# A change to a kernel

A Trainium2 kernel in raw Bass. Each change is traced through the code before it is run; then its result is given, and at the end why.

## The inputs

From the reference program:

~~~python
D_MODEL = 1024
BATCH = 1
SEQ = 2048
DEPTH = 1
CHUNK = 64
HEAD_DIM = 64
SB_WIDTH = D_MODEL // 2
N_SB_HEADS = SB_WIDTH // HEAD_DIM
POOL_WINDOWS = (2, 4, 8, 16)
N_POOL_GROUPS = len(POOL_WINDOWS)
POOL_WIDTH = D_MODEL // 2
POOL_GROUP_DIM = POOL_WIDTH // N_POOL_GROUPS
N_BRANCHES = 2
MIX_PROJ_WIDTH = 3 * SB_WIDTH + POOL_WIDTH + N_BRANCHES * D_MODEL
Q_BLOCK = 128
N_EXPERT_GROUPS = 4
EXPERTS_PER_GROUP = 8
N_EXPERTS = N_EXPERT_GROUPS * EXPERTS_PER_GROUP
TOP_K_INNER = 2
D_EXPERT = D_MODEL // 2
MOE_BLOCK = 256
N_MOD = 6
EPS = 1e-6
kernel_name = 'hybrid_stickbreak_pool_hmoe_block'
_drawn_inputs = setup_inputs
def setup_inputs(seed: int = 0) -> dict:
    key = jax.random.key(seed)
    ks = jax.random.split(key, 20)
    f32 = jnp.float32
    def nrm(k, shape, scale):
        return jax.random.normal(k, shape, f32) * scale
    L = DEPTH
    return {
        'x': nrm(ks[0], (BATCH, SEQ, D_MODEL), 1.0),
        'c': nrm(ks[1], (BATCH, D_MODEL), 1.0),
        'norm1_g': 1.0 + nrm(ks[2], (L, D_MODEL), 0.05),
        'norm2_g': 1.0 + nrm(ks[3], (L, D_MODEL), 0.05),
        'w_ada': nrm(ks[4], (L, D_MODEL, N_MOD * D_MODEL), 0.5 * D_MODEL ** -0.5),
        'b_ada': nrm(ks[5], (L, N_MOD * D_MODEL), 0.01),
        'w_in': nrm(ks[6], (L, D_MODEL, MIX_PROJ_WIDTH), D_MODEL ** -0.5),
        'pool_w': nrm(ks[7], (L, N_POOL_GROUPS, POOL_GROUP_DIM, POOL_GROUP_DIM), POOL_GROUP_DIM ** -0.5),
        'pool_scale': 1.0 + nrm(ks[8], (L, POOL_WIDTH), 0.1),
        'w_branch_sb': nrm(ks[9], (L, SB_WIDTH, D_MODEL), SB_WIDTH ** -0.5),
        'w_branch_pool': nrm(ks[10], (L, POOL_WIDTH, D_MODEL), POOL_WIDTH ** -0.5),
        'w_out': nrm(ks[11], (L, D_MODEL, D_MODEL), D_MODEL ** -0.5),
        'w_route_group': nrm(ks[12], (L, D_MODEL, N_EXPERT_GROUPS), D_MODEL ** -0.5),
        'b_route_group': nrm(ks[13], (L, N_EXPERT_GROUPS), 0.01),
        'w_route_expert': nrm(ks[14], (L, N_EXPERT_GROUPS, D_MODEL, EXPERTS_PER_GROUP), D_MODEL ** -0.5),
        'b_route_expert': nrm(ks[15], (L, N_EXPERT_GROUPS, EXPERTS_PER_GROUP), 0.01),
        'w_exp_gate': nrm(ks[16], (L, N_EXPERTS, D_MODEL, D_EXPERT), D_MODEL ** -0.5),
        'w_exp_up': nrm(ks[17], (L, N_EXPERTS, D_MODEL, D_EXPERT), D_MODEL ** -0.5),
        'w_exp_down': nrm(ks[18], (L, N_EXPERTS, D_EXPERT, D_MODEL), D_EXPERT ** -0.5),
        'norm_f_g': 1.0 + nrm(ks[19], (D_MODEL,), 0.05),
    }
def setup_inputs(seed=0):
    import zlib
    import numpy as np
    out = dict(_drawn_inputs(seed))
    spreads = {}
    factors = {'norm1_g': 4.256,
     'norm2_g': 3.151,
     'b_ada': 4.518,
     'pool_scale': 3.355,
     'b_route_group': 8.0,
     'b_route_expert': 8.0}
    for name, (base, spread) in spreads.items():
        noise = np.random.default_rng([zlib.crc32(name.encode()), seed]).standard_normal(out[name].shape)
        drawn = base * np.exp(spread * noise) if base else spread * noise
        out[name] = __import__('jax').numpy.asarray(drawn.astype(out[name].dtype))
    for name, factor in factors.items():
        out[name] = (out[name] * factor).astype(out[name].dtype)
    return out
~~~

## The kernel

This version passes the check below. Parts that the changes do not touch are left out, as marked.

~~~python
from contextlib import ExitStack
import concourse.bass as bass
from concourse import mybir
ALU = mybir.AluOpType
ACT = mybir.ActivationFunctionType
AX_X = mybir.AxisListType.X
F32 = mybir.dt.float32
I32 = mybir.dt.int32
U32 = mybir.dt.uint32
F32R = mybir.dt.float32r
ds = bass.ds
P = 128
SEQ, D = 2048, 1024
KD = D // P
TILES = SEQ // P
BANK = 512
HD = 64
SBW = D // 2
PAIRS = SBW // P
POOLW = D // 2
# ... lines 21 to 24 left out
EG, EPG = 4, 8
NE = EG * EPG
F = D // 2
KF = F // P
BLOCKS = 2 * SEQ // P + NE
SLOTS = (BLOCKS + 1) * P
K_OFF, V_OFF, P_OFF, GS_OFF, GP_OFF = SBW, 2 * SBW, 3 * SBW, 3 * SBW + POOLW, 3 * SBW + POOLW + D
# ... lines 32 to 35 left out
    def sb(self, name, shape, dt=F32):
        return self.stack.enter_context(self.nc.sbuf_tensor(f"{self.tag}_{name}", shape, dt))
    def ps(self, name, shape, dt=F32):
        return self.stack.enter_context(self.nc.psum_tensor(f"{self.tag}_{name}", shape, dt))
    def sem(self, name):
        handle = self.stack.enter_context(self.nc.semaphore(f"{self.tag}_{name}"))
        self.numbers.append(handle.num)
        return handle
# ... lines 44 to 51 left out
        def _(pool):
            pool.sem_clear(range(first, end))
def constants_phase(nc, const):
    with ExitStack() as stack:
        s = Scope(nc, stack, "cst")
        filled, cut, ints, floats = s.sem("filled"), s.sem("cut"), s.sem("ints"), s.sem("floats")
        iota_i = s.sb("iota_i", [P, 64], I32)
        block = stack.enter_context(nc.Block())
# ... lines 60 to 81 stand in the diff
                               compare_op=ALU.is_gt, fill=1.0, base=0, pattern=[[1, P]],
                               channel_multiplier=-1).then_inc(cut, 1)
            pool.iota(iota_i[:], [[1, 64]], base=0, channel_multiplier=0).then_inc(ints, 1)
# ... lines 85 to 91 stand in the diff
    with ExitStack() as stack:
        s = Scope(nc, stack, "ada")
        w = s.sb("w", [P, SLOTS_W, KD, BANK])
        c_col, c_sig, c_act = s.sb("c_col", [P, KD]), s.sb("c_sig", [P, KD]), s.sb("c_act", [P, KD])
        c_wide = s.sb("c_wide", [P, KD, P])
        ones = s.sb("ones", [P, P])
        g = s.sb("g", [P, 2, D])
        out = s.ps("out", [P, SLOTS_W, BANK])
        w_loaded = s.sems("w_loaded", SLOTS_W)
# ... lines 101 to 104 left out
        block = stack.enter_context(nc.Block())
        @block.sync
        def _(sp):
            sp.dma_start(c_col[:], ins["c"][0].rearrange("(p k) -> p k", k=KD)).then_inc(c_loaded, 16)
            sp.dma_start(mod1[:], ins["b_ada"][0:1, 0:2 * D].partition_broadcast(P)).then_inc(b_loaded, 16)
            sp.dma_start(mod2[:], ins["b_ada"][0:1, 2 * D:5 * D].partition_broadcast(P)).then_inc(b_loaded, 16)
            sp.dma_start(gate2[:], ins["b_ada"][0:1, 5 * D:].partition_broadcast(P)).then_inc(b_loaded, 16)
            with sp.Fori(0, N // SLOTS_W) as i:
                for u in range(SLOTS_W):
                    sp.wait_ge(product_done, i * SLOTS_W + u + 1)
                    sp.dma_start(w[:, u], w_ada[:, :, ds(i * (SLOTS_W * BANK) + u * BANK, BANK)]).then_inc(w_loaded[u], 16)
        @block.scalar
        def _(act):
            act.dma_start(g[:, 0], ins["norm1_g"][0:1].partition_broadcast(P)).then_inc(g_loaded, 16)
            act.dma_start(g[:, 1], ins["norm2_g"][0:1].partition_broadcast(P)).then_inc(g_loaded, 16)
            act.wait_ge(c_loaded, 16)
            act.activation(c_sig[:], c_col[:], ACT.Sigmoid).then_inc(sig_done, 1)
        @block.tensor
        def _(pe):
            pe.sem_inc(product_done, SLOTS_W)
            pe.wait_ge(wide_done, KD)
            with pe.Fori(0, N // SLOTS_W) as i:
                for u in range(SLOTS_W):
                    pe.wait_ge(w_loaded[u], i * 16 + 16)
                    pe.wait_ge(added, i * SLOTS_W + u + 1)
                    for k in range(KD):
                        mm = pe.matmul(out[:, u], c_wide[:, k], w[:, u, k], start=(k == 0), stop=(k == KD - 1))
                    mm.then_inc(product_done, 1)
        @block.vector
        def _(dve):
            dve.sem_inc(added, SLOTS_W)
            dve.memset(ones[:], 1.0).then_inc(ones_set, 1)
# ... lines 137 to 140 left out
            for k in range(KD):
                dve.tensor_scalar(c_wide[:, k], ones[:], c_act[:, k:k + 1], None, ALU.mult).then_inc(wide_done, 1)
            dve.wait_ge(b_loaded, 48)
            for n in range(N):
                dve.wait_ge(product_done, SLOTS_W + n + 1)
                out_row, at = (mod1, 0) if n * BANK < 2 * D else (mod2, 2 * D) if n * BANK < 5 * D else (gate2, 5 * D)
                part = out_row[:, n * BANK - at:(n + 1) * BANK - at]
                dve.tensor_tensor(part, part, out[:, n % SLOTS_W], ALU.add).then_inc(added, 1)
            dve.wait_ge(added, SLOTS_W + N)
            dve.wait_ge(g_loaded, 32)
            for j, scale in enumerate((mod1[:, D:2 * D], mod2[:, 2 * D:3 * D])):
                dve.scalar_tensor_tensor(scale, scale, 1.0, g[:, j], ALU.add, ALU.mult).then_inc(act_done, 1)
            dve.wait_ge(act_done, 3)
def norm1_phase(nc, ins, const, mod1, hT):
    with ExitStack() as stack:
# ... lines 156 to 159 left out
        turned = s.ps("turned", [P, 2, KD * P])
# ... lines 161 to 165 left out
        block = stack.enter_context(nc.Block())
        @block.sync
        def _(sp):
            with sp.Fori(0, TILES // 2) as i:
                for u in range(2):
                    sp.wait_ge(scaled, 2 * i + u + 1)
                    sp.dma_start(x[:, u], ins["x"][0, ds(i * (2 * P) + u * P, P), :]).then_inc(x_loaded[u], 16)
        @block.scalar
        def _(act):
# ... lines 175 to 180 left out
            def evacuate(i, u):
                act.wait_ge(turn_done, 2 * i + (u + 3))
                act.copy(hT[:, :, ds(i * (2 * P) + u * P, P)], turned[:, u].rearrange("p (k t) -> p k t", k=KD)).then_inc(hT_done, 1)
            act.sem_inc(hT_done, 2)
# ... lines 185 to 195 left out
        def _(dve):
            dve.sem_inc(scaled, 2)
            with dve.Fori(0, TILES // 2) as i:
                for u in range(2):
                    dve.wait_ge(rms_done, 2 * i + u + 1)
                    dve.reciprocal(rstd[:, u:u + 1], rms[:, u:u + 1]).then_inc(rstd_done, 1)
                    dve.wait_ge(rstd_done, 2 * i + u + 1)
                    dve.wait_ge(turn_done, 2 * i + u + 1)
                    dve.scalar_tensor_tensor(h[:, u], x[:, u], rstd[:, u:u + 1], scale, ALU.mult, ALU.mult).then_inc(scaled, 1)
                    dve.wait_ge(scaled, 2 * i + (u + 3))
                    dve.tensor_tensor(h[:, u], h[:, u], shift, ALU.add).then_inc(h_done, 1)
        @block.tensor
        def _(pe):
            pe.sem_inc(turn_done, 2)
            with pe.Fori(0, TILES // 2) as i:
                for u in range(2):
                    pe.wait_ge(h_done, 2 * i + u + 1)
                    pe.wait_ge(hT_done, 2 * i + u + 1)
                    for k in range(KD):
                        mm = pe.transpose(turned[:, u, k * P:(k + 1) * P], h[:, u, k * P:(k + 1) * P], const["ident"][:])
# ... lines 216 to 243 stand in the diff
        w_in = ins["w_in"][0].rearrange("(k p) n -> p k n", p=P)
# ... lines 245 to 293 stand in the diff
                        pe.wait_ge(prod_done, at(g, n, h))
                        if n >= 1:
                            pe.wait_ge(prodT_done, at(g, n - 1, h))
                        for b in range(m):
                            mm = pe.transpose(turned[:, h, b * P:(b + 1) * P], prod[:, h, n % 2, b * P:(b + 1) * P],
                                              const["ident"][:])
                        mm.then_inc(turn_done, 1)
                def weigh(n):
                    q, k, m, first, last = steps[n]
                    for h in range(2):
                        if first and q:
# ... lines 305 to 317 stand in the diff
                    turn(n)
# ... lines 319 to 337 stand in the diff
                        act.wait_ge(z_done, at(g, n, h))
                        if n >= 2:
                            act.wait_ge(prod_done, at(g, n - 2, h))
# ... lines 341 to 347 stand in the diff
                    for h in range(2):
                        act.wait_ge(turn_done, at(g, n, h))
                        if n >= 2:
                            act.wait_ge(pv_done, at(g, n - 2, h))
# ... lines 352 to 365 stand in the diff
                            dve.wait_ge(turn_done, at(g, n - 2, h))
                        start = 1.0
                        if n >= 1:
                            dve.wait_ge(prod_done, at(g, n - 1, h))
                        if not first:
                            start = prod[:, h, (n - 1) % 2, BANK - 1:BANK]
                        mask = const["causal"][:, 0:m * P] if first else const["causal"][:, P:P + 1].to_broadcast([P, m * P])
                        dve.tensor_tensor_scan(prod[:, h, n % 2, 0:m * P], stay[:, h, n % 2, 0:m * P], mask, start,
                                               ALU.mult, ALU.max).then_inc(prod_done, 1)
                    for q_done, n_done in last_step.items():
                        if n_done == n - 2:
                            copy_o(q_done)
                for q_done, n_done in last_step.items():
                    if n_done >= N - 2:
# ... lines 380 to 394 stand in the diff
                    sp.wait_ge(o_done, g * TILES + (q + 1))
                    sp.dma_start(o_dram[q * P:(q + 1) * P, ds(g * P, P)], o[:, q % 2]).then_inc(o_stored[q % 2], 16)
            for u in range(2):
                sp.wait_ge(o_stored[u], 16 + 8 * TILES * PAIRS)
def pool_phase(nc, ins, const, hT, opT_dram):
    L = SEQ + PAD
    CH = SEQ // BANK
    with ExitStack() as stack:
# ... lines 403 to 408 left out
        mean = s.sb("mean", [P, 2, SEQ])
        inv = s.sb("inv", [P, PAD])
        opT = s.sb("opT", [P, SEQ])
        proj, mapped = s.ps("proj", [P, 4, BANK]), s.ps("mapped", [P, 4, BANK])
        w_loaded, small_loaded, filled = s.sems("w_loaded", 2), s.sem("small_loaded"), s.sem("filled")
        proj_done, pT_done, dve_done = s.sem("proj_done"), s.sem("pT_done"), s.sem("dve_done")
        mean_done, map_done, opT_done, stored = s.sem("mean_done"), s.sem("map_done"), s.sem("opT_done"), s.sem("stored")
        w_in = ins["w_in"][0].rearrange("(k p) n -> p k n", p=P)
        block = stack.enter_context(nc.Block())
        @block.sync
        def _(sp):
            sp.dma_start(w2[:], ins["pool_w"][0].rearrange("g c n -> c g n")).then_inc(small_loaded, 16)
            sp.dma_start(p_scale[:], ins["pool_scale"][0].rearrange("(g p) -> p g", p=P), allow_slow_non_contiguous=True).then_inc(small_loaded, 16)
            for g in range(GROUPS):
                if g >= 2:
                    sp.wait_ge(proj_done, CH * (g - 1))
                sp.dma_start(w[:, g % 2], w_in[:, :, P_OFF + g * P:P_OFF + (g + 1) * P]).then_inc(w_loaded[g % 2], 16)
# ... lines 426 to 430 left out
        def _(pe):
            def project(g):
                pe.wait_ge(w_loaded[g % 2], 16 * (g // 2 + 1))
                for c in range(CH):
                    if g:
                        pe.wait_ge(pT_done, CH * (g - 1) + c + 1)
                    for k in range(KD):
                        mm = pe.matmul(proj[:, c], w[:, g % 2, k], hT[:, k, c * BANK:(c + 1) * BANK],
                                       start=(k == 0), stop=(k == KD - 1))
                    mm.then_inc(proj_done, 1)
# ... lines 441 to 455 left out
        def _(act):
            def take(g):
                for c in range(CH):
                    act.wait_ge(proj_done, CH * g + c + 1)
                    if g >= 2:
                        act.wait_ge(mean_done, g - 1)
                    act.copy(pT[:, g % 2, c * BANK:(c + 1) * BANK], proj[:, c]).then_inc(pT_done, 1)
# ... lines 463 to 470 left out
            for g in range(GROUPS):
                take(g)
# ... lines 473 to 476 left out
        def _(pool):
            for b in (pT, sums):
                for u in range(2):
                    pool.memset(b[:, u, SEQ:L], 0.0).then_inc(filled, 1)
            for j in range(PAD):
                pool.memset(inv[:, j:j + 1], 1.0 / (PAD - j)).then_inc(filled, 1)
        @block.vector
        def _(dve):
# ... lines 485 to 490 left out
            dve.wait_ge(filled, 4 + PAD)
            for g, width in enumerate(WINDOWS):
# ... lines 493 to 495 left out
                for level in range(g + 1):
                    out = sums[:, level % 2]
                    chained(dve.tensor_tensor(out[:, 0:SEQ], src[:, 0:SEQ], src[:, 1 << level:SEQ + (1 << level)], ALU.add))
# ... lines 499 to 502 left out
                chained(dve.scalar_tensor_tensor(m[:, 0:SEQ - tail], src[:, 0:SEQ - tail], 1.0 / width,
                                                 p[:, 0:SEQ - tail], ALU.mult, ALU.subtract))
                chained(dve.tensor_tensor(m[:, SEQ - tail:SEQ], src[:, SEQ - tail:SEQ], inv[:, PAD - tail:PAD], ALU.mult))
                dve.tensor_tensor(m[:, SEQ - tail:SEQ], m[:, SEQ - tail:SEQ], p[:, SEQ - tail:SEQ],
                                  ALU.subtract).then_inc(mean_done, 1)
def branches_phase(nc, ins, const, hT, o_dram, opT_dram, mT_dram):
    NB, TB, KS = SEQ // BANK, BANK // P, SBW // P
    UNITS = 2 * KD
    with ExitStack() as stack:
        s = Scope(nc, stack, "mix")
        PARTS = ("high", "low")
        raw_g, raw_b = s.sb("raw_g", [P, 2, KD, P]), s.sb("raw_b", [P, 2, KS, P])
        wg = [[s.sb(f"wg{j}_{part}", [P, KD, P], F32R) for part in PARTS] for j in range(2)]
        wb = [[s.sb(f"wb{j}_{part}", [P, KS, P], F32R) for part in PARTS] for j in range(2)]
        o, op = s.sb("o", [P, 2, SBW]), s.sb("op", [P, 2, BANK])
        hTb = [s.sb(f"hT_{part}", [P, KD, BANK], F32R) for part in PARTS]
        oT = [s.sb(f"oT_{part}", [P, KS, BANK], F32R) for part in PARTS]
        opT = [s.sb(f"opT_{part}", [P, KS, BANK], F32R) for part in PARTS]
        gate, part = s.sb("gate", [P, 2, BANK]), s.sb("part", [P, 2, BANK])
        mT = s.sb("mT", [P, BANK])
        gate_ps, branch_ps, turned = s.ps("gate_ps", [P, 2, BANK]), s.ps("branch_ps", [P, 2, BANK]), s.ps("turned", [P, 2, BANK])
        w_loaded, o_loaded, op_loaded, stored = s.sems("w_loaded", 2), s.sems("o_loaded", 2), s.sems("op_loaded", 2), s.sem("stored")
        w_high, wg_low, w_low = s.sem("w_high"), s.sem("wg_low"), s.sem("w_low")
# ... lines 526 to 529 left out
        w_in = ins["w_in"][0].rearrange("(k p) n -> p k n", p=P)
        w_sb = ins["w_branch_sb"][0].rearrange("(k p) n -> p k n", p=P)
        w_pl = ins["w_branch_pool"][0].rearrange("(k p) n -> p k n", p=P)
        block = stack.enter_context(nc.Block())
        @block.sync
        def _(sp):
            with sp.Fori(0, NB) as b:
                with sp.Fori(0, KD) as d:
                    for j, (off, wbr) in enumerate(((GS_OFF, w_sb), (GP_OFF, w_pl))):
                        sp.wait_ge(w_low, b * UNITS + 2 * d + (j + 1))
                        sp.dma_start(raw_g[:, j], w_in[:, :, ds(d * P + off, P)]).then_inc(w_loaded[j], 16)
                        sp.dma_start(raw_b[:, j], wbr[:, :, ds(d * P, P)]).then_inc(w_loaded[j], 16)
        @block.gpsimd
        def _(pool):
            with pool.Fori(0, NB) as b:
                for t in range(TB):
                    pool.wait_ge(turn_done, b * TB + (t + 1))
                    pool.dma_start(o[:, t % 2], o_dram[ds(b * BANK + t * P, P), :]).then_inc(o_loaded[t % 2], 16)
                for k in range(KS):
                    pool.wait_ge(opT_low, b * KS + (k + 1))
                    pool.dma_start(op[:, k % 2], opT_dram[k * P:(k + 1) * P, ds(b * BANK, BANK)]).then_inc(op_loaded[k % 2], 16)
        @block.tensor
        def _(pe):
            def product(to, w, x, blocks, before=None):
                for k in range(blocks):
# ... lines 555 to 558 left out
                    mm = pe.matmul(to, w[1][:, k], x[0][:, k], start=False, stop=(k == blocks - 1))
                return mm
            def unit(b, d, j, first, between=None):
                n = b * UNITS + 2 * d + j
                pe.wait_ge(w_low, n + 3)
# ... lines 564 to 572 left out
            pe.sem_inc(turn_done, 2)
            pe.sem_inc(branch_mm, 2)
            pe.sem_inc(gate_mm, 1)
            def turn(b):
                for t in range(TB):
# ... lines 578 to 580 left out
                    for k in range(KS):
                        mm = pe.transpose(turned[:, t % 2, k * P:(k + 1) * P], o[:, t % 2, k * P:(k + 1) * P], const["ident"][:])
                    mm.then_inc(turn_done, 1)
# ... lines 584 to 589 left out
        def all_units(eng, split_hT, start, unit, split, finish, hT_before):
            def tokens(b, more):
# ... lines 592 to 612 left out
        def columns(b, k):
            return hT[:, k, b * BANK:(b + 1) * BANK] if isinstance(b, int) else hT[:, k, ds(b * BANK, BANK)]
# ... lines 615 to 649 left out
        def _(dve):
            def low(out, source, high, done):
                dve.tensor_tensor(out, source, high.bitcast(F32), ALU.subtract).then_inc(done, 1)
# ... lines 653 to 687 left out
def output_phase(nc, ins, const, mod2, logits, mT_dram, x2_dram, h2_dram):
    with ExitStack() as stack:
        s = Scope(nc, stack, "out")
        PARTS = ("high", "low")
# ... lines 692 to 696 left out
        hT = [s.sb(f"hT{u}", [P, KD, P]) for u in range(2)]
# ... lines 698 to 702 left out
        turned = s.ps("turned", [P, KD * P])
        routed = s.ps("routed", [P, 2, BANK])
        w_loaded, m_loaded, x_loaded, wr_loaded = s.sems("w_loaded", 2), s.sems("m_loaded", 2), s.sems("x_loaded", 2), s.sem("wr_loaded")
        w_high, w_low, m_high, m_low = s.sem("w_high"), s.sem("w_low"), s.sem("m_high"), s.sem("m_low")
        x2_stored, h_stored = s.sems("x2_stored", 2), s.sems("h_stored", 2)
        proj_done, gate_done, x2_done = s.sem("proj_done"), s.sem("gate_done"), s.sem("x2_done")
# ... lines 709 to 714 left out
        block = stack.enter_context(nc.Block())
        @block.gpsimd
        def _(pool):
            def load(i, u):
                pool.wait_ge(m_low, 2 * i + (u + 1))
                pool.dma_start(raw_m[:, u], merged[:, :, ds(i * (2 * P) + u * P, P)]).then_inc(m_loaded[u], 16)
                pool.wait_ge(normed, 2 * i + (u + 1))
                pool.wait_ge(x2_stored[u], i * 16 + 16)
                pool.dma_start(x[:, u], ins["x"][0, ds(i * (2 * P) + u * P, P), :]).then_inc(x_loaded[u], 16)
            with pool.Fori(0, TILES // 2) as i:
                for u in range(2):
                    load(i, u)
# ... lines 727 to 833 left out
            def low(out, source, high, done):
                dve.tensor_tensor(out, source, high.bitcast(F32), ALU.subtract).then_inc(done, 1)
# ... lines 836 to 854 left out
            def take(i, u):
                dve.wait_ge(route_done, 2 * i + (u + 3))
                dve.tensor_tensor(logits[:, ds(2 * i + u, 1), :].rearrange("p a n -> p (a n)"), routed[:, u, 0:EG + NE],
                                  bias[:], ALU.add).then_inc(logits_done, 1)
# ... lines 859 to 906 left out
        either, earlier = s.sb("either", [P, T, NE]), s.sb("earlier", [P, T + 1, NE])
        place, picked = s.sb("place", [P, T, NE]), s.sb("picked", [P, 2, T, NE])
        count_i, filled_i = s.sb("count_i", [P, NE], I32), s.sb("filled_i", [P, NE], I32)
        filled, end, base = s.sb("filled", [P, NE]), s.sb("end", [P, NE]), s.sb("base", [P, NE])
# ... lines 911 to 919 left out
        block = stack.enter_context(nc.Block())
# ... lines 921 to 996 left out
        def _(act):
            act.wait_ge(done, at["group_gap"])
            act.activation(tmp4[:], tmp4[:], ACT.Exp).then_inc(exp_done, 1)
            act.wait_ge(done, at["best_gap"])
            act.activation(gap[:], gap[:], ACT.Sigmoid).then_inc(weight_done, 1)
        @block.tensor
        def _(pe):
            pe.wait_ge(done, at["counted"])
            pe.matmul(rank[:], const["before"][:], either[:].rearrange("p t e -> p (t e)"), start=True, stop=False)
            pe.matmul(rank[:], const["ones"][:], earlier[:, 0:T].rearrange("p t e -> p (t e)"), start=False, stop=True)
            pe.matmul(total[:, 0:NE], const["ones"][:], earlier[:, T], start=True, stop=True).then_inc(ranked, 1)
        @block.gpsimd
        def _(pool):
            pool.wait_ge(done, at["zero_rows"])
            pool.dma_start(slot_row_dram.rearrange("(p n) a -> p (n a)", p=P), zero_rows[:]).then_inc(zero_stored, 16)
            pool.wait_ge(zero_stored, 16)
            pool.wait_ge(done, at["slots"])
            for j in range(2):
                for t in range(T):
                    pool.indirect_dma_start(slot_row_dram, bass.IndirectOffsetOnAxis(ap=slot[:, j, t:t + 1], axis=0),
                                            const["rows"][:, t:t + 1], None).then_inc(scattered, 16)
            pool.wait_ge(scattered, 16 * 2 * T)
def experts_phase(nc, ins, const, gate2, tables, slot_row_dram, h2_dram, y_dram):
    ZERO_COLS = 256
    HALF = KD * F // 2
    PIECES = 6
    GATE, UP, DOWN = (0, 1), (2, 3), (4, 5)
    ON_POOL = (3, 5)
    with ExitStack() as stack:
        s = Scope(nc, stack, "moe")
        raw = s.sb("raw", [P, PIECES, HALF])
        high, low = s.sb("high", [P, PIECES, HALF], F32R), s.sb("low", [P, PIECES, HALF], F32R)
# ... lines 1029 to 1032 left out
        hT = [[s.sb(f"hT{u}_{part}", [P, KD, P], F32R) for part in ("high", "low")] for u in range(2)]
        sig, gated, act_h = s.sb("sig", [P, F]), s.sb("gated", [P, F]), s.sb("act_h", [P, F])
        act_hT = [s.sb(f"act_hT_{part}", [P, KF, P], F32R) for part in ("high", "low")]
# ... lines 1036 to 1038 left out
        turned = s.ps("turned", [P, KD * P])
# ... lines 1040 to 1044 left out
        raw_loaded, high_done, low_done = s.sems("raw_loaded", PIECES), s.sems("high_done", PIECES), s.sems("low_done", PIECES)
# ... lines 1046 to 1054 left out
        source = (w_gate, w_gate, w_up, w_up, w_down, w_down)
        block = stack.enter_context(nc.Block())
# ... lines 1057 to 1071 left out
        def _(sp):
            def load(n, pieces):
                with sp.If(is_new(sp, n)):
                    e = sp.value_load(tables["expert"][0:1, ds(n, 1)], min_val=0, max_val=NE - 1)
                    o = ordinal(sp, n)
                    for c in pieces:
                        sp.wait_ge(low_done[c], o)
                        sp.dma_start(raw[:, c], source[c][ds(e, 1), :, (c % 2) * HALF:(c % 2 + 1) * HALF].rearrange(
                            "e p n -> (e p) n")).then_inc(raw_loaded[c], 16)
# ... lines 1081 to 1127 left out
        def _(pe):
            def product(out, x, pieces, cols):
                k_half = HALF // cols
                for c in range(cols // BANK):
                    for k in range(2 * k_half):
                        at = (k % k_half) * cols + c * BANK
                        w_high = high[:, pieces[k // k_half], at:at + BANK]
                        w_low = low[:, pieces[k // k_half], at:at + BANK]
# ... lines 1136 to 1138 left out
                        mm = pe.matmul(to, x[1][:, k], w_high, start=False, stop=(k == 2 * k_half - 1))
# ... lines 1140 to 1143 left out
            def turn(n, u, i):
                pe.wait_ge(h_loaded[u], 16 * i + 16)
                pe.wait_ge(hT_low, n + 1)
                for k in range(KD):
                    mm = pe.transpose(turned[:, k * P:(k + 1) * P], h[u][:].rearrange("p (c k) -> p k c", k=KD)[:, k],
                                      const["ident"][:])
                mm.then_inc(turn_done, 1)
            def turn_hidden(n):
                pe.wait_ge(act_done, n + 2)
                pe.wait_ge(act_hT_low, n + 1)
                for k in range(KF):
                    mm = pe.transpose(turned2[:, k * P:(k + 1) * P], act_h[:].rearrange("p (f k) -> p k f", k=KF)[:, k],
# ... lines 1156 to 1182 left out
            pe.transpose(turned2[:, 0:BLOCKS + 1], row_blocks_f[:], const["ident"][0:BLOCKS + 1, 0:BLOCKS + 1]).then_inc(rows_turned, 1)
# ... lines 1184 to 1189 left out
        def _(act):
            def split_high(c, o):
                act.wait_ge(raw_loaded[c], 16 * o)
                act.copy(high[:, c], raw[:, c]).then_inc(high_done[c], 1)
# ... lines 1194 to 1208 left out
            def copy_hT(n, u):
                act.wait_ge(turn_done, n + 3)
                act.wait_ge(up_done, n + 1)
                act.copy(hT[u][0][:].rearrange("p k t -> p (k t)"), turned[:]).then_inc(hT_high, 1)
            def copy_act_hT(n):
                act.wait_ge(turn2_done, n + 1)
                act.wait_ge(down_done, n + 2)
                act.copy(act_hT[0][:].rearrange("p k t -> p (k t)"), turned2[:]).then_inc(act_hT_high, 1)
            def store(n, u):
                act.wait_ge(y_done, n + 2)
                act.dma_start(y_dram[ds(n * P, P), :], y[:, u]).then_inc(stored[u], 16)
# ... lines 1220 to 1231 left out
            for u in range(2):
                act.sem_inc(stored[u], 16)
# ... lines 1234 to 1244 left out
        def _(dve):
# ... lines 1246 to 1248 left out
            def split_piece(n, pieces):
                with dve.If(is_new(dve, n)):
                    o = ordinal(dve, n)
                    for c in pieces:
                        split_low(dve, c, o)
            def copy_hT(n, u):
                dve.wait_ge(hT_high, n + 1)
                dve.tensor_tensor(hT[u][1][:].rearrange("p k t -> p (k t)"), turned[:],
                                  hT[u][0][:].rearrange("p k t -> p (k t)").bitcast(F32), ALU.subtract).then_inc(hT_low, 1)
            def copy_act_hT(n):
                dve.wait_ge(act_hT_high, n + 1)
                dve.tensor_tensor(act_hT[1][:].rearrange("p k t -> p (k t)"), turned2[:],
                                  act_hT[0][:].rearrange("p k t -> p (k t)").bitcast(F32), ALU.subtract).then_inc(act_hT_low, 1)
            def take(n, u, i):
                dve.wait_ge(down_done, n + 3)
                dve.wait_ge(stored[u], 16 * i + 16)
                dve.tensor_tensor(y[:, u], down[:], gate2[:], ALU.mult).then_inc(y_done, 1)
            def work(n, u, i, first, last):
# ... lines 1267 to 1271 left out
                if not last:
                    copy_hT(n + 1, 1 - u)
                    split_piece(n + 1, GATE)
# ... lines 1275 to 1279 left out
                if not last:
                    split_piece(n + 1, UP[:1])
                if not first:
                    take(n - 1, 1 - u, i - 1 + u)
            dve.memset(zero[:], 0.0).then_inc(zero_set, 1)
            for c in GATE + UP[:1] + DOWN[:1]:
                dve.sem_inc(low_done[c], 1)
            dve.sem_inc(hT_low, 1)
            dve.sem_inc(gated_done, 1)
            dve.sem_inc(act_done, 1)
            dve.sem_inc(act_hT_low, 1)
            dve.sem_inc(y_done, 1)
# ... lines 1292 to 1301 left out
            take(2 * more + 1, 1, more)
def final_phase(nc, ins, const, weight, slot, x2_dram, y_dram, out):
    with ExitStack() as stack:
# ... lines 1305 to 1314 left out
        block = stack.enter_context(nc.Block())
        @block.gpsimd
        def _(pool):
            for t in range(TILES):
                if t >= B:
                    pool.wait_ge(x3_done, t - B + 1)
                for j, y in enumerate((ya, yb)):
                    pool.indirect_dma_start(y[t % B][:], None, y_dram,
                                            bass.IndirectOffsetOnAxis(ap=slot[:, j, t:t + 1], axis=0)).then_inc(y_loaded[t % B], 16)
# ... lines 1324 to 1373 left out
def hybrid_layer_kernel(nc, ins, out):
    Scope.numbers = []
    o_dram = nc.dram_tensor("o_rows", [SEQ, SBW], F32, kind="Internal").ap()
    opT_dram = nc.dram_tensor("opT_rows", [POOLW, SEQ], F32, kind="Internal").ap()
    mT_dram = nc.dram_tensor("mT_rows", [D, SEQ], F32, kind="Internal").ap()
    x2_dram = nc.dram_tensor("x2_rows", [SEQ, D], F32, kind="Internal").ap()
    h2_dram = nc.dram_tensor("h2_rows", [SEQ, D], F32, kind="Internal").ap()
    y_dram = nc.dram_tensor("y_rows", [(BLOCKS + 1) * P, D], F32, kind="Internal").ap()
    slot_row_dram = nc.dram_tensor("slot_rows", [SLOTS, 1], U32, kind="Internal").ap()
# ... lines 1383 to 1389 stand in the diff
        gate2 = s.sb("gate2", [P, D])
        logits = s.sb("logits", [P, TILES, EG + NE])
        weight, slot = s.sb("weight", [P, 2, TILES]), s.sb("slot", [P, 2, TILES], U32)
        constants_phase(nc, const)
        with nc.sbuf_tensor("mod2", [P, 3 * D], F32) as mod2:
            with nc.sbuf_tensor("hT", [P, KD, SEQ], F32) as hT:
                with nc.sbuf_tensor("mod1", [P, 2 * D], F32) as mod1:
                    modulation_phase(nc, ins, mod1, mod2, gate2)
                    norm1_phase(nc, ins, const, mod1, hT)
                attention_phase(nc, ins, const, hT, o_dram)
                clear_phase(nc)
                pool_phase(nc, ins, const, hT, opT_dram)
                branches_phase(nc, ins, const, hT, o_dram, opT_dram, mT_dram)
# ... lines 1403 to 1408 left out
_INS = ["x", "c", "norm1_g", "norm2_g", "w_ada", "b_ada", "w_in", "pool_w", "pool_scale", "w_branch_sb",
        "w_branch_pool", "w_out", "w_route_group", "b_route_group", "w_route_expert", "b_route_expert",
        "w_exp_gate", "w_exp_up", "w_exp_down", "norm_f_g"]
def kernel(**inputs):
# ... lines 1413 to 1417 left out
    for name in _INS:
# ... lines 1419 to 1423 left out
        ins[name] = nc.dram_tensor(f"in_{name}", a.shape, mybir.dt.from_np(a.dtype), kind="ExternalInput").ap()
    out = nc.dram_tensor("out_rows", (1, SEQ, D), F32, kind="ExternalOutput").ap()
# ... lines 1426 to 1428 left out
~~~

## The check

Each version is built for the chip and then run in the instruction-level simulator with its race detector on. The run must end, and the outputs must be finite and agree with the reference within bounds. A version can fail by a data race, a semaphore race, a deadlock, NaN or inf, wrong values, a read of memory that it has not written, or a refusal by the build. The simulator fills memory that was never written with NaN and refuses most reads of bytes that still belong to an earlier tile.

## Change 1, to the kernel above

~~~diff
--- before.py
+++ after.py
@@ -60,22 +60,13 @@
         @block.gpsimd
         def _(pool):
             pool.memset(const["ident"][:], 0.0).then_inc(filled, 1)
-            pool.memset(const["step"][:], 0.0).then_inc(filled, 1)
-            pool.memset(const["corner"][:], 0.0).then_inc(filled, 1)
             pool.memset(const["before"][:], 1.0).then_inc(filled, 1)
             pool.memset(const["ones"][:], 1.0).then_inc(filled, 1)
             pool.memset(const["causal"][:], 0.0).then_inc(filled, 1)
             pool.memset(const["eps"][:], EPS).then_inc(filled, 1)
-            pool.wait_ge(filled, 7)
+            pool.wait_ge(filled, 5)
             pool.affine_select(out=const["ident"][:], in_=const["ident"][:], compare_op=ALU.not_equal,
                                fill=1.0, base=0, pattern=[[-1, P]], channel_multiplier=1).then_inc(cut, 1)
-            pool.affine_select(out=const["step"][:], in_=const["step"][:], compare_op=ALU.not_equal,
-                               fill=-1.0, base=0, pattern=[[-1, P]], channel_multiplier=1).then_inc(cut, 1)
-            pool.wait_ge(cut, 2)
-            pool.affine_select(out=const["step"][:], in_=const["step"][:], compare_op=ALU.not_equal,
-                               fill=1.0, base=-1, pattern=[[-1, P]], channel_multiplier=1).then_inc(cut, 1)
-            pool.affine_select(out=const["corner"][:], in_=const["corner"][:], compare_op=ALU.not_equal,
-                               fill=1.0, base=P - 1, pattern=[[-1, P]], channel_multiplier=P).then_inc(cut, 1)
             pool.affine_select(out=const["before"][:], in_=const["before"][:], compare_op=ALU.is_gt,
                                fill=0.0, base=0, pattern=[[1, P]], channel_multiplier=-1).then_inc(cut, 1)
             pool.affine_select(out=const["causal"][:, 0:P], in_=const["causal"][:, 0:P],
@@ -85,7 +76,7 @@
             pool.iota(const["rows"][:], [[P, TILES]], base=0, channel_multiplier=1).then_inc(ints, 1)
             pool.wait_ge(ints, 2)
             pool.tensor_copy(const["iota"][:], iota_i[:]).then_inc(floats, 1)
-            pool.wait_ge(cut, 6)
+            pool.wait_ge(cut, 3)
             pool.wait_ge(floats, 1)
 def modulation_phase(nc, ins, mod1, mod2, gate2):
     SLOTS_W, N = 3, 6 * D // BANK
@@ -216,28 +207,40 @@
                     mm.then_inc(turn_done, 1)
 def attention_phase(nc, ins, const, hT, o_dram):
     CHUNK = BANK // P
+    CHUNKS = SEQ // BANK
+    RING = 3
     steps = []
     for q in range(TILES):
         for k in range(q, TILES, CHUNK):
             steps.append((q, k, min(CHUNK, TILES - k), k == q, k + CHUNK >= TILES))
     N = len(steps)
-    JOBS = 16
-    W_JOBS = 12
+    PIECES = CHUNKS * KD
     last_step = {q: n for n, (q, _, _, _, last) in enumerate(steps) if last}
+    WEIGHTS_AT = 8
     with ExitStack() as stack:
         s = Scope(nc, stack, "att")
-        w = s.sb("w", [P, 3, KD, P])
-        qT, kT = s.sb("qT", [P, SEQ]), s.sb("kT", [P, SEQ])
-        v, dv = s.sb("v", [P, TILES + 1, P]), s.sb("dv", [P, TILES, P])
+        PARTS = ("high", "low")
+        raw = s.sb("raw", [P, KD, P])
+        w = [s.sb(f"w_{part}", [P, 3, KD, P], F32R) for part in PARTS]
+        piece = [s.sb(f"piece_{part}", [P, RING, BANK], F32R) for part in PARTS]
+        q_sides = [s.sb(f"q_sides{h}", [P, SEQ], F32R) for h in range(2)]
+        k_twice = [s.sb(f"k_twice{h}", [P, SEQ], F32R) for h in range(2)]
+        k_low = s.sb("k_low", [P, SEQ], F32R)
+        vT = s.sb("vT", [P, SEQ + 1])
+        dv = s.sb("dv", [P, TILES, P])
         stay = s.sb("stay", [P, 2, 2, BANK])
         prod = s.sb("prod", [P, 2, 2, BANK])
+        dvT = prod[:, 0]
         prodT = [[s.sb(f"prodT{u}{h}", [P, BANK]) for h in range(2)] for u in range(2)]
         o = s.sb("o", [P, 2, P])
         z = s.ps("z", [P, 4, BANK])
         turned = s.ps("turned", [P, 2, BANK])
         acc = s.ps("acc", [P, 2, BANK])
-        w_loaded, v_pad = s.sem("w_loaded"), s.sem("v_pad")
-        proj_done, copied_act, copied_dve = s.sem("proj_done"), s.sem("copied_act"), s.sem("copied_dve")
+        banks = ((z[:, 0], z[:, 1], z[:, 2]), (z[:, 3], turned[:, 0], turned[:, 1]))
+        w_loaded, w_high, w_low, v_pad = s.sem("w_loaded"), s.sem("w_high"), s.sem("w_low"), s.sem("v_pad")
+        piece_high, piece_low, piece_used = s.sem("piece_high"), s.sem("piece_low"), s.sem("piece_used")
+        high_done, low_done = s.sem("high_done"), s.sem("low_done")
+        dvT_done, dv_turned, dv_done = s.sem("dvT_done"), s.sem("dv_turned"), s.sem("dv_done")
         z_done, stay_done, prod_done = s.sem("z_done"), s.sem("stay_done"), s.sem("prod_done")
         turn_done, prodT_done, pv_done = s.sem("turn_done"), s.sem("prodT_done"), s.sem("pv_done")
         o_done, o_stored = s.sem("o_done"), s.sems("o_stored", 2)
@@ -245,49 +248,37 @@
         block = stack.enter_context(nc.Block())
         def at(g, n, h):
             return g * (2 * N) + (2 * n + h + 1)
-        @block.gpsimd
-        def _(pool):
-            pool.memset(v[:, TILES], 0.0).then_inc(v_pad, 1)
+        def side(h, other=False):
+            a = HD * (1 - h if other else h)
+            return slice(a, a + HD)
         @block.tensor
         def _(pe):
-            def bank_free(g, n):
-                if n >= 4:
-                    pe.wait_ge(copied_dve if n % 2 else copied_act, g * (JOBS // 2) + ((n - 4) // 2 + 1))
+            pe.sem_inc(piece_used, RING)
             pe.wait_ge(v_pad, 1)
             with pe.Fori(0, PAIRS) as g:
-                pe.wait_ge(w_loaded, g * 48 + 48)
-                for n in range(JOBS):
-                    bank_free(g, n)
-                    c = n % 4
-                    if n < 8:
-                        for k in range(KD):
-                            mm = pe.matmul(z[:, c], w[:, n // 4, k], hT[:, k, c * BANK:(c + 1) * BANK],
-                                           start=(k == 0), stop=(k == KD - 1))
-                    elif n < 12:
-                        for t in range(4):
-                            at_t = (4 * c + t) * P
-                            for k in range(KD):
-                                mm = pe.matmul(z[:, c, t * P:(t + 1) * P], hT[:, k, at_t:at_t + P], w[:, 2, k],
-                                               start=(k == 0), stop=(k == KD - 1))
-                    else:
-                        if n == 12:
-                            pe.wait_ge(copied_act, g * (JOBS // 2) + 6)
-                            pe.wait_ge(copied_dve, g * (JOBS // 2) + 6)
-                        pe.matmul(z[:, c], const["step"][:], v[:, 4 * c:4 * c + 4].rearrange("p t n -> p (t n)"),
-                                  start=True, stop=False)
-                        mm = pe.matmul(z[:, c], const["corner"][:],
-                                       v[:, 4 * c + 1:4 * c + 5].rearrange("p t n -> p (t n)"),
-                                       start=False, stop=True)
-                    mm.then_inc(proj_done, 1)
-                pe.wait_ge(copied_act, g * (JOBS // 2) + JOBS // 2)
-                pe.wait_ge(copied_dve, g * (JOBS // 2) + JOBS // 2)
+                pe.wait_ge(w_low, g * 3 + 3)
+                for c in range(CHUNKS):
+                    if c >= 2:
+                        pe.wait_ge(high_done, g * (7 * CHUNKS) + 7 * (c - 1))
+                        pe.wait_ge(low_done, g * (4 * CHUNKS) + 4 * (c - 1))
+                    for k in range(KD):
+                        n = c * KD + k
+                        pe.wait_ge(piece_low, g * PIECES + (n + 1))
+                        for j in range(3):
+                            for a, b in ((0, 0), (0, 1), (1, 0)):
+                                mm = pe.matmul(banks[c % 2][j], w[a][:, j, k], piece[b][:, n % RING],
+                                               start=(k == 0 and a + b == 0), stop=(k == KD - 1 and a == 1))
+                        mm.then_inc(piece_used, 1)
+                pe.wait_ge(high_done, g * (7 * CHUNKS) + 7 * CHUNKS)
+                pe.wait_ge(low_done, g * (4 * CHUNKS) + 4 * CHUNKS)
                 def scores(n):
                     q, k, m, _, _ = steps[n]
                     for h in range(2):
                         if n >= 2:
                             pe.wait_ge(stay_done, at(g, n - 2, h))
-                        pe.matmul(z[:, 2 * (n % 2) + h, 0:m * P], qT[h * HD:(h + 1) * HD, q * P:(q + 1) * P],
-                                  kT[h * HD:(h + 1) * HD, k * P:(k + m) * P], start=True, stop=True).then_inc(z_done, 1)
+                        out, queries, keys = z[:, 2 * (n % 2) + h, 0:m * P], slice(q * P, (q + 1) * P), slice(k * P, (k + m) * P)
+                        pe.matmul(out, q_sides[h][:, queries], k_twice[h][:, keys], start=True, stop=False)
+                        pe.matmul(out, q_sides[h][side(h), queries], k_low[side(h), keys], start=False, stop=True).then_inc(z_done, 1)
                 def turn(n):
                     m = steps[n][2]
                     for h in range(2):
@@ -305,13 +296,21 @@
                             pe.wait_ge(o_done, g * TILES + q)
                         pe.wait_ge(prodT_done, at(g, n, h))
                         if first:
-                            pe.matmul(acc[:, h, 0:HD], const["ones"][0:1, :], v[0:1, q, h * HD:(h + 1) * HD],
-                                      start=True, stop=False)
+                            pe.matmul(acc[:, h, 0:HD], vT[side(h), q * P:q * P + 1].to_broadcast([HD, P]),
+                                      const["ident"][side(h), side(h)], start=True, stop=False)
                         for b in range(m):
                             mm = pe.matmul(acc[:, h, 0:HD], prodT[n % 2][h][:, b * P:(b + 1) * P],
                                            dv[:, k + b, h * HD:(h + 1) * HD], start=False, stop=(last and b == m - 1))
                         mm.then_inc(pv_done, 1)
                 scores(0)
+                for c in range(CHUNKS):
+                    pe.wait_ge(dvT_done, g * CHUNKS + (c + 1))
+                    if c >= 2:
+                        pe.wait_ge(dv_done, g * CHUNKS + (c - 1))
+                    for t in range(CHUNK):
+                        mm = pe.transpose(turned[:, c % 2, t * P:(t + 1) * P], dvT[:, c % 2, t * P:(t + 1) * P], const["ident"][:])
+                    mm.then_inc(dv_turned, 1)
+                pe.wait_ge(dv_done, g * CHUNKS + CHUNKS)
                 for n in range(N):
                     if n + 1 < N:
                         scores(n + 1)
@@ -319,19 +318,37 @@
                     if n >= 1:
                         weigh(n - 1)
                 weigh(N - 1)
-        def copy_job(eng, copy, g, n):
-            c = n % 4
-            eng.wait_ge(proj_done, g * JOBS + (n + 1))
-            if n < 8:
-                out = (qT, kT)[n // 4][:, c * BANK:(c + 1) * BANK]
-            else:
-                out = (v, dv)[(n - 8) // 4][:, 4 * c:4 * c + 4].rearrange("p t n -> p (t n)")
-            return copy(out, z[:, c])
+        def projections(eng, g, split_piece, take):
+            for n in range(PIECES):
+                if n % KD == RING and n > KD:
+                    take(g, n // KD - 1)
+                split_piece(g, n)
+            take(g, CHUNKS - 1)
+        def columns(n):
+            return hT[:, n % KD, (n // KD) * BANK:(n // KD + 1) * BANK]
         @block.scalar
         def _(act):
+            def split_weights(i):
+                for j in range(3):
+                    act.wait_ge(w_loaded, i * 48 + 16 * (j + 1))
+                    act.copy(w[0][:, j], raw[:]).then_inc(w_high, 1)
+            def split_piece(g, n):
+                act.wait_ge(piece_used, g * PIECES + (n + 1))
+                act.copy(piece[0][:, n % RING], columns(n)).then_inc(piece_high, 1)
+            def take(g, c):
+                tokens = slice(c * BANK, (c + 1) * BANK)
+                act.wait_ge(piece_used, g * PIECES + (RING + KD * (c + 1)))
+                q_bank, k_bank, v_bank = banks[c % 2]
+                for h in range(2):
+                    act.copy(q_sides[h][side(h), tokens], q_bank[side(h)]).then_inc(high_done, 1)
+                for h in range(2):
+                    act.copy(k_twice[h][side(h), tokens], k_bank[side(h)]).then_inc(high_done, 1)
+                for h in range(2):
+                    act.copy(k_twice[h][side(h, other=True), tokens], k_bank[side(h)]).then_inc(high_done, 1)
+                act.copy(vT[:, tokens], v_bank).then_inc(high_done, 1)
+            split_weights(0)
             with act.Fori(0, PAIRS) as g:
-                for n in range(0, JOBS, 2):
-                    copy_job(act, act.copy, g, n).then_inc(copied_act, 1)
+                projections(act, g, split_piece, take)
                 def stays(n):
                     m = steps[n][2]
                     for h in range(2):
@@ -341,7 +358,13 @@
                         act.activation(stay[:, h, n % 2, 0:m * P], z[:, 2 * (n % 2) + h, 0:m * P], ACT.Sigmoid,
                                        scale=-HD ** -0.5).then_inc(stay_done, 1)
                 stays(0)
+                for c in range(CHUNKS):
+                    act.wait_ge(dv_turned, g * CHUNKS + (c + 1))
+                    act.copy(dv[:, c * CHUNK:(c + 1) * CHUNK].rearrange("p t n -> p (t n)"), turned[:, c % 2]).then_inc(dv_done, 1)
                 for n in range(N):
+                    if n == WEIGHTS_AT:
+                        with act.If(g < PAIRS - 1):
+                            split_weights(g + 1)
                     if n + 1 < N:
                         stays(n + 1)
                     m = steps[n][2]
@@ -352,14 +375,43 @@
                         act.copy(prodT[n % 2][h][:, 0:m * P], turned[:, h, 0:m * P]).then_inc(prodT_done, 1)
         @block.vector
         def _(dve):
+            def low(out, source, high):
+                return dve.tensor_tensor(out, source, high.bitcast(F32), ALU.subtract)
+            def split_weights(i):
+                for j in range(3):
+                    dve.wait_ge(w_high, i * 3 + (j + 1))
+                    low(w[1][:, j], raw[:], w[0][:, j]).then_inc(w_low, 1)
+            def split_piece(g, n):
+                dve.wait_ge(piece_high, g * PIECES + (n + 1))
+                low(piece[1][:, n % RING], columns(n), piece[0][:, n % RING]).then_inc(piece_low, 1)
+            def take(g, c):
+                tokens = slice(c * BANK, (c + 1) * BANK)
+                q_bank, k_bank, _ = banks[c % 2]
+                dve.wait_ge(high_done, g * (7 * CHUNKS) + (7 * c + 4))
+                for h in range(2):
+                    low(q_sides[h][side(h, other=True), tokens], q_bank[side(h)], q_sides[h][side(h), tokens]).then_inc(low_done, 1)
+                for h in range(2):
+                    low(k_low[side(h), tokens], k_bank[side(h)], k_twice[h][side(h), tokens]).then_inc(low_done, 1)
+            dve.memset(vT[:, SEQ:SEQ + 1], 0.0).then_inc(v_pad, 1)
+            split_weights(0)
             with dve.Fori(0, PAIRS) as g:
-                for n in range(1, JOBS, 2):
-                    copy_job(dve, dve.tensor_copy, g, n).then_inc(copied_dve, 1)
+                projections(dve, g, split_piece, take)
+                dve.wait_ge(high_done, g * (7 * CHUNKS) + 7 * CHUNKS)
+                dve.wait_ge(v_pad, 1)
+                for c in range(CHUNKS):
+                    if c >= 2:
+                        dve.wait_ge(dv_turned, g * CHUNKS + (c - 1))
+                    dve.tensor_tensor(dvT[:, c % 2], vT[:, c * BANK + 1:(c + 1) * BANK + 1], vT[:, c * BANK:(c + 1) * BANK],
+                                      ALU.subtract).then_inc(dvT_done, 1)
+                dve.wait_ge(dv_turned, g * CHUNKS + CHUNKS)
                 def copy_o(q):
                     dve.wait_ge(pv_done, at(g, last_step[q], 1))
                     dve.wait_ge(o_stored[q % 2], g * (8 * TILES) + 16 * (q // 2 + 1))
                     dve.tensor_copy(o[:, q % 2].rearrange("p (h n) -> p h n", h=2), acc[:, :, 0:HD]).then_inc(o_done, 1)
                 for n, (q, k, m, first, last) in enumerate(steps):
+                    if n == WEIGHTS_AT:
+                        with dve.If(g < PAIRS - 1):
+                            split_weights(g + 1)
                     for h in range(2):
                         dve.wait_ge(stay_done, at(g, n, h))
                         if n >= 2:
@@ -380,15 +432,16 @@
                         copy_o(q_done)
         @block.sync
         def _(sp):
+            def load(g):
+                for j, off in enumerate((0, K_OFF, V_OFF)):
+                    if not isinstance(g, int) or j:
+                        sp.wait_ge(w_low, g * 3 + j)
+                    sp.dma_start(raw[:], w_in[:, :, off:off + P] if isinstance(g, int) else
+                                 w_in[:, :, ds(g * P + off, P)]).then_inc(w_loaded, 16)
             sp.sem_inc(o_stored[0], 16)
             sp.sem_inc(o_stored[1], 16)
-            def load(g):
-                for j, off in enumerate((0, K_OFF, V_OFF)):
-                    sp.dma_start(w[:, j], w_in[:, :, ds(g * P + off, P)]).then_inc(w_loaded, 16)
             load(0)
             with sp.Fori(0, PAIRS) as g:
-                sp.wait_ge(proj_done, g * JOBS + W_JOBS)
-                sp.nop(nofuse=True)
                 with sp.If(g < PAIRS - 1):
                     load(g + 1)
                 for q in range(TILES):
@@ -1383,7 +1436,7 @@
     with ExitStack() as stack:
         s = Scope(nc, stack, "all")
         const = {
-            "ident": s.sb("ident", [P, P]), "step": s.sb("step", [P, P]), "corner": s.sb("corner", [P, P]),
+            "ident": s.sb("ident", [P, P]),
             "before": s.sb("before", [P, P]), "ones": s.sb("ones", [P, P]), "causal": s.sb("causal", [P, BANK]),
             "eps": s.sb("eps", [P, 1]), "iota": s.sb("iota", [P, 64]), "rows": s.sb("rows", [P, TILES], U32),
         }
~~~

### Trace

1. Hunks in order.
 - Constants: `step` and `corner` go. `filled` is awaited at 5, `cut` at 3.
 - Attention setup: new `raw`, `w` high/low, `piece` ring of 3, `q_sides`, `k_twice`, `k_low`, `vT`, `dvT = prod[:, 0]`. `banks` regroups z and turned. New semaphores.
 - PE: projections from split pieces, two-matmul scores, a new start row in `weigh`, and transposes for dv.
 - ACT: `split_weights`, `split_piece`, `take`, dv copies, and a weight split at n == 8.
 - DVE: the low parts, the vT pad, and dvT differences.
 - SP: `load` through the single `raw`, with the proj_done wait and the nop removed.
 - Outer constants: two tiles fewer.

2. Constants. The remaining memsets are ident, before, ones, causal and eps: 5. The remaining selects are ident, before and causal: 3. The only printed readers of step and corner were the removed attention matmuls. Counts agree.

3. SBUF space in bytes per partition.
 - Outer: ident, before and ones 1536, causal 2048, eps 4, iota 256, rows 64, gate2 4096, logits 2304, weight and slot 256. Sum 10564. With mod2 12288 and hT 65536: 88388.
 - Attention: raw 4096, w 24576, piece 12288, q_sides 16384, k_twice 16384, k_low 8192, vT 8196, dv 8192, stay 8192, prod 8192, prodT 8192, o 1024. Sum 123908.
 - Total 212296. The Trainium skill's SBUF page gives 224 − 16, about 208 KiB usable, which is about 212,800. That leaves about 500 bytes, enough for small rounding of eps and vT. PSUM is 4 + 2 + 2 = 8 banks.

4. Weight load. `load(0)`: q goes at once, k waits w_low 1, v waits w_low 2. Each w_low follows w_high, so both readers of `raw` are finished before the overwrite. For `load(g+1)` with g=0 the waits are 3, 4, 5. Does SP, held at 4 until the split at n == 8, starve `copy_o`? Steps of q=0 are n=0..3, q=1 are 4..7, q=2 are 8..11. `copy_o(0)` runs at n=5 and `copy_o(1)` at n=9, and both find the initial 16. `copy_o(2)` needs 32 only at n=13. ACT reaches n=8 after turn 7, which needs prod 7, and DVE finishes that before its own n=8. The two engines meet there and SP supplies the loads. No cycle. The old w is free, since ACT's turn_done wait places PE past the projections. At g=3 all three skip.

5. Piece ring. piece_used starts at 3. Piece n waits n+1, and slot n%3 was released by piece n−3 at count 3+(n−2) = n+1. At g=1, n=0 the wait is 33, while slot 0's last user is piece 30 (count 34). Is that a lost piece? ACT's `take(g, 3)` has already waited for 3+32 = 35, which closes it. DVE writes the low slot only after piece_high, so it inherits the wait.

6. Projection schedule. Takes fall at n=11, 19, 27 and the end. `take(0)` waits piece_used 11, meaning pieces 0..7 are consumed; pieces through 10 are already supplied. PE at chunk 2 (n=16) needs high_done 7 and low_done 4, given by `take(0)`. Chunk 3 (n=24) needs 14 and 8, given at n=19. Chunks 0 and 2 use z0..z2; chunks 1 and 3 use z3 and both turned banks. At the next g, the last z reads precede prod_done(N−1), awaited by turn, and the last turned reads precede prodT_done(N−1), awaited by weigh. Start is set only at k=0 on the high-high product, with one group per bank.

7. `take` on two engines. ACT's increments are q0, q1, k0, k1, two more k reads, then v. DVE starts at `7 * c + 4`, so its SBUF inputs are all written. But ACT's copies 5 and 6 read k_bank, and DVE's third and fourth operations read k_bank too, with no direct edge. Do they collide? The bytes are only read, so no data changes by order. The PSUM page says simultaneous ScalarE and VectorE reads of one bank × quadrant are a collision. DVE first does two 512-column q_bank reads, about (120+512)/0.96 = 658 ns each, 1.3 µs in all. ACT's two k copies take about (172+512)/1.2 = 570 ns each, 1.14 µs. By estimate ACT has left k_bank, narrowly. This is a margin of timing, not an order, and it stays open as a risk.

8. Operands of `low`. One input is PSUM, the other SBUF, with equal start partitions, and the output goes to the other half at 0 or 64. There is only one SBUF input, so the mixed-quadrant hazard does not arise. Both matmul operands are F32R, and the subtraction uses a float32 bitcast.

9. Scores. For head h, q_sides holds q high on its side and q low on the other, and k_twice holds k high on both. K=128 gives qh·kh + ql·kh, and the K=64 matmul adds qh·kl from matching partitions. Only low·low is lost, a small term. All q/k writes are covered by high_done 28 and low_done 16.

10. dv. The old step/corner product was v[j+1] − v[j]. The new `vT[:, +1] − vT` is the same, with column 2048 zeroed once under v_pad, and tokens writes stop at 2047. Chunk c's transpose lands in turned[c%2]. For c=2 PE waits dv_done 1 and DVE waits dv_turned 1, which are the right reuse counts. DVE awaits dv_turned 4 before prod is written, so dvT's alias is free. At the next g, high_done places DVE after PE's last prod reads. PE awaits dv_done 4 before turn(0) reuses turned, while scores(0) uses z only.

11. Start row. `vT[side(h), q*P:q*P+1]` broadcast to [64,128] against the identity's diagonal block gives v[n] at token qP on every row, the old value. Both operands are fp32 with equal partitions. The zero step is on a read. ACT overwrites vT at the next g only after piece_used, hence after weigh.

12. PE row groups. K=64 and K=128 writes follow each other into one bank. The old code's K=1 then K=128 in acc had a similar form, but the new start at row 64 is different. The skill records collisions between row tiles of one tiling mode; these are a partial tile and a full array, and the skill does not say more. The matmuls are issued in program order.

13. Weighing. Counts, values, aliases and space close. The riskiest new access is DVE's k_bank read beside ACT's fifth and sixth copies, which share no written bytes and are separated by the q_bank operations only in time. If anything fires first it would be a bank conflict there. The forecast is a pass, with that reservation and the margin of about 500 bytes.

Verdict before the run: it passes the check (chance of passing: 73 in 100).

### Result

The version failed with a data race.

~~~text
PsumBankConflict: PSUM bank conflict (core 0): DVE READ(att_z) and the earlier Activation READ(att_z) both use PSUM bank 1, partitions 0-31, and nothing orders them: the earlier instruction is Activation instruction #70 and engine DVE is only synchronized with Activation instructions through #69.
Prior Instruction I-2219 : ACT TensorCopy out=[dt.float32r@att_k_twice0_set+131072:[[2048, 64], [1, 512]]] in=[dt.float32@att_z_set+512:[[2048, 64], [1, 512]]]  update:S[att_high_done]++1
Current Instruction I-3073 : DVE TensorTensor out=[dt.float32r@att_k_low_set:[[2048, 64], [1, 512]]] in=[dt.float32@att_z_set+512:[[2048, 64], [1, 512]], dt.float32@att_k_twice0_set:[[2048, 64], [1, 512]]] op=AluOpType.subtract  update:S[att_low_done]++1
~~~

## Trying a fix

Step 7 found this. Activation instruction #70 is the fifth copy, into `k_twice0` from partition 64; DVE's `k_low` subtraction reads the same `z` bank 1. The wait at `7 * c + 4` covers only #69. DVE must await `7 * c + 6` before reading `k_bank`, covering the sixth copy too.

~~~diff
--- before.py
+++ after.py
@@ -391,4 +391,5 @@
                 for h in range(2):
                     low(q_sides[h][side(h, other=True), tokens], q_bank[side(h)], q_sides[h][side(h), tokens]).then_inc(low_done, 1)
+                dve.wait_ge(high_done, g * (7 * CHUNKS) + (7 * c + 6))
                 for h in range(2):
                     low(k_low[side(h), tokens], k_bank[side(h)], k_twice[h][side(h), tokens]).then_inc(low_done, 1)
~~~

The two ACT copies of `k_bank` now finish before DVE reads that bank; ACT's seventh copy reads `v_bank`, a different bank. ACT needs nothing from DVE's low parts to reach count `7 * c + 6`, so no cycle arises, and no total or buffer changes. What remains is a fault hidden so far: accuracy, the row group change in `acc`, or another bank pair in the dv stage. The printed waits there appear to close. Chance of passing: 85 in 100.

The patched version passed the check.

The run confirms the added wait: the patched version passes, and the patch cures the fault. It was not run on a chip. "DVE must await `7 * c + 6` before reading `k_bank`" asks slightly too much. The first `k_low` read takes the partitions of the fifth copy, so `7 * c + 5` is enough for it. Only the second read, on the sixth copy's partitions, needs `7 * c + 6`. "ACT needs nothing from DVE's low parts" is false: `piece_used` rests on `piece_low` and, from chunk 2, on `low_done`. It needs none from the same chunk's `take`.

## Why change 1 failed

The deciding rule is in the message, and the Trainium skill's PSUM page agrees: ScalarE and VectorE may not access one bank and quadrant at once, two reads included. It reports error 1004 and wrong data for overlapping reads. Before the change, `copy_job` gave banks 0 and 2 to ACT and 1 and 3 to DVE. Two DVE reads of `q_bank` now come between, so harm on a chip is possible but not shown.

The trace in hindsight. Step 7 found the exact pair, "no direct edge", and cited the bank rule, then left it as no more than a risk because "By estimate ACT has left k_bank, narrowly". It said that the margin is "not an order", yet no order means a conflict for the check, whatever the durations. Counting `high_done` would have decided it: DVE waits for 4 of the 7 increments in a chunk, while ACT's readers of `k_bank` end at the sixth.

Step 8 is too wide. "There is only one SBUF input" holds in `take`, but the `low` calls of `split_weights` and `split_piece` have two. Both start at partition 0, so its conclusion about mixed quadrants stands. "The output goes to the other half" holds for `q_sides` alone; `k_low` stays on its own side.

Step 13 rightly named this access as the riskiest, but let the timing estimate carry the forecast of a pass. The waits leave the pair unordered in every run, yet that was ranked as a possibility. Step 12 left the row groups open; the patched version keeps those matmuls and the check raises nothing, which settles nothing for the chip.

To carry over. When a change lets two engines access one PSUM bank in the same quadrant, even only to read, count the semaphore value after the earlier engine's last such access and check that the other engine's access is ordered after it. An estimate of durations does not replace that wait, even where neither engine writes.
